# A change to a kernel

A Trainium2 kernel in raw Bass. Each change is traced through the code before it is run; then its result is given, and at the end why.

## The inputs

From the reference program:

~~~python
D_MODEL = 2048
BATCH = 1
SEQ = 512
DEPTH = 1
DEC_BATCH = 8
DEC_SEQ = 1
PAST_LEN = 4096
PAGE_SIZE = 128
SSD_EXPAND = 2
D_INNER = SSD_EXPAND * D_MODEL
SSD_HEADDIM = 64
SSD_HEADS = D_INNER // SSD_HEADDIM
SSD_GROUPS = 8
SSD_STATE = 128
SSD_CONV = 4
SSD_CHUNK = 128
CONV_DIM = D_INNER + 2 * SSD_GROUPS * SSD_STATE
MLP_CHUNK = 128
D_GATE = D_MODEL
MLP_GROUPS = 16
MLP_GROUP_DIM = D_GATE // MLP_GROUPS
PEER_HEADS = 8
PEER_KEYS = 128
PEER_EXPERTS = PEER_KEYS * PEER_KEYS
PEER_DKEY = 256
PEER_TOPK = 16
PEER_BLOCK = 128
DN_ALPHA = (2.0 * DEPTH) ** 0.25
DN_BETA = (8.0 * DEPTH) ** -0.25
LN_EPS = 1e-5
RMS_EPS = 1e-5
D_IN_PROJ = D_INNER + CONV_DIM + SSD_HEADS + 2 * D_GATE + 2 * D_MODEL
IN_SPLITS = (D_INNER, D_INNER + CONV_DIM, D_INNER + CONV_DIM + SSD_HEADS,
             D_INNER + CONV_DIM + SSD_HEADS + 2 * D_GATE)
kernel_name = "hybrid_ssd_chunkmlp_peer_step"
~~~

The reference program's inputs, by name, type and shape:

~~~text
x_prompt: float32 [1, 512, 2048]
x_sample: float32 [8, 1, 2048]
state_conv: float32 [1, 8, 3, 6144]
state_ssm: float32 [1, 8, 64, 64, 128]
w_in: float32 [1, 2048, 18496]
conv_w: float32 [1, 4, 6144]
conv_b: float32 [1, 6144]
dt_bias: float32 [1, 64]
a_log: float32 [1, 64]
d_skip: float32 [1, 64]
ssd_norm_w: float32 [1, 4096]
sgu_ln_g: float32 [1, 2048]
sgu_ln_b: float32 [1, 2048]
sgu_w: float32 [1, 16, 128, 128]
sgu_b: float32 [1, 16, 128]
w_branch_a: float32 [1, 4096, 2048]
w_branch_b: float32 [1, 2048, 2048]
w_out: float32 [1, 2048, 2048]
ln1_g: float32 [1, 2048]
ln1_b: float32 [1, 2048]
peer_wq: float32 [1, 2048, 2048]
peer_keys: float32 [1, 8, 2, 128, 128]
peer_u: float32 [1, 16384, 2048]
peer_v: float32 [1, 16384, 2048]
ln2_g: float32 [1, 2048]
ln2_b: float32 [1, 2048]
~~~

## The kernel

This version passes the check below. Parts that the changes do not touch are left out, as marked.

~~~python
from contextlib import ExitStack, contextmanager
import numpy as np
import concourse.bass as bass
from concourse import mybir
F32 = mybir.dt.float32
FR = mybir.dt.float32r
U32 = mybir.dt.uint32
ALU = mybir.AluOpType
ACT = mybir.ActivationFunctionType
AX_X = mybir.AxisListType.X
P = 128
D = 2048
KB = D // P
TP = 512
NS = 8
T = TP + NS
H2 = T // 2
CH = 4
G = 8
HG = 8
HD = 64
NH = G * HG
GT = HG * HD // P
# ... lines 24 to 27 left out
ALPHA = 2.0 ** 0.25
PH = 8
TOPK = 16
NB = 5
NEG = -3.0e38
WCOLS = KB * P
# ... lines 34 to 50 left out
class Order:
    def __init__(self, eng, sem):
        self.eng, self.sem, self.base, self.n = eng, sem, 0, 0
    def __call__(self, ins):
        ins.then_inc(self.sem, 1)
        self.n += 1
        self.eng.wait_ge(self.sem, self.base + self.n)
    @contextmanager
    def body(self, i, count, per):
        before = self.base + self.n
# ... lines 61 to 69 left out
class Kernel:
    def __init__(self, nc, a, o):
        self.nc, self.a, self.o = nc, a, o
    def sem(self, name):
        handle = self.nc.alloc_semaphore(name=name)
        self.phase_sems.append(handle)
        return handle
    def alone(self, eng):
        key = str(eng.engine)
        if key not in self.ticks:
            self.ticks[key] = self.sem("tick_" + key.split(".")[-1] + str(len(self.nc.allocations)))
        eng.sem_inc(self.ticks[key], 1)
# ... lines 82 to 85 left out
    def load_weight(self, sp, n, j):
        sp.wait_ge(self.w_split, n - 1)
        sp.dma_start(self.w_raw[:, j, :], self.a["w_tiles"][n]).then_inc(self.w_in[j], 16)
    def stream(self, sp, first, total):
        last = first + total == N_TILES
        with sp.Fori(0, total // 2 - (1 if last else 0)) as i:
            for j in range(2):
                self.load_weight(sp, 2 * i + (first + 2 + j), j)
    def hi(self, act, n):
        j, n, half = n
        act.wait_ge(self.w_in[j], half * 16 + 16)
        act.wait_ge(self.gemm_ready, 2 * n + READY0 - 2)
        act.copy(self.wh[:, j, :], self.w_raw[:, j, :]).then_inc(self.w_hi, 1)
    def lo(self, dve, n):
        j, n, half = n
        dve.wait_ge(self.w_hi, n + 1)
        dve.tensor_tensor(self.wl[:, j, :], self.w_raw[:, j, :], self.wh[:, j, :].bitcast(F32),
                          ALU.subtract).then_inc(self.w_split, 1)
# ... lines 104 to 106 left out
    def turns(self, eng, first, total, body):
        last = 1 if first + total == N_TILES else 0
        with eng.Fori(0, total // 2 - last) as i:
# ... lines 110 to 114 left out
    def gemm(self, pe, n, j, pair_ready=None, between=None):
        for h in range(2):
# ... lines 117 to 121 left out
            hs = slice(h * H2, (h + 1) * H2)
            for k in range(KB):
# ... lines 124 to 126 left out
                o = self.bank[h][:, 0:H2]
                pe.matmul(o, self.wh[:, j, ks], self.ah[:, k, hs], start=(k == 0), stop=False)
                pe.matmul(o, self.wh[:, j, ks], self.al[:, k, hs], start=False, stop=False)
                last = pe.matmul(o, self.wl[:, j, ks], self.ah[:, k, hs], start=False, stop=(k == KB - 1))
            last.then_inc(self.gemm_ready, 1)
    def gemms(self, pe, first, total, pair_ready=None, started=False):
# ... lines 133 to 137 left out
        with pe.Fori(0, total // 2 - peel) as i:
            for j in range(2):
                self.gemm(pe, 2 * i + (first + 2 * peel + j), j)
    def build(self):
        nc = self.nc
        self.root = ExitStack()
        self.phase_sems, self.ticks = [], {}
        self.w_in = [nc.alloc_semaphore(name=f"w_in{j}") for j in range(2)]
        self.w_hi, self.w_split, self.gemm_ready, self.gemm_free = (
            nc.alloc_semaphore(name=n) for n in ("w_hi", "w_split", "gemm_ready", "gemm_free"))
        with self.root:
            sb = lambda name, shape, dt=F32: self.root.enter_context(nc.sbuf_tensor(name, shape, dt))
            self.ident = sb("ident", [P, P])
# ... lines 151 to 156 left out
            self.psum = self.root.enter_context(nc.psum_tensor("psum", [P, 8, 512], F32))
            self.bank = [self.psum[:, i, :] for i in range(8)]
            eid, gates = sb("expert", [P, NB, P], U32), sb("gates", [P, NB, P])
            eidT, gatesT = sb("expert_smp", [P, NS], U32), sb("gates_smp", [P, NS])
            htok = sb("shared", [P, NB, D])
            self.shared = htok[:].rearrange("p b d -> p (b d)")
            full = self.shared[:, 0:KB * T].rearrange("p (k t) -> p k t", k=KB)
            with ExitStack() as gemm:
                gs = lambda name, shape, dt=F32: gemm.enter_context(nc.sbuf_tensor(name, shape, dt))
                self.ah, self.al = gs("acts_hi", [P, KB, T], FR), gs("acts_lo", [P, KB, T], FR)
# ... lines 167 to 177 left out
                self.project_out(full, htok)
# ... lines 179 to 181 left out
            self.experts(htok, eid, gates, eidT, gatesT)
    def split_hi(self, act, src, hi_done, ready=None):
        for k in range(KB):
            if ready:
                act.wait_ge(*ready(k))
            act.copy(self.ah[:, k, :], src[:, k, :]).then_inc(hi_done, 1)
    def split_lo(self, dve, src, hi_done, pair_ready, base=0):
        for k in range(KB):
# ... lines 190 to 192 left out
    def tables(self, st, xT):
        nc, a = self.nc, self.a
        tab = st.enter_context(nc.sbuf_tensor("dt_tab", [P, G, 4, CH, HG], F32))
        stab = st.enter_context(nc.sbuf_tensor("dt_smp", [P, G, 2, GT, NS], F32))
        NC = CH * NH
        W = NC + NS
        with ExitStack() as tmp:
            sb = lambda name, shape, dt=F32: tmp.enter_context(nc.sbuf_tensor(name, shape, dt))
            wdt = sb("wdt", [P, KB, NH])
            rows = sb("dt_rows", [P, 2 * NH + 2])
            v = {n: sb("sp_" + n, [P, W]) for n in ("x", "n", "u", "w", "l", "d", "m", "t")}
            dtA, acum, dte = sb("dtA", [P, W]), sb("acum", [P, NC]), sb("dte", [P, NC])
# ... lines 205 to 216 stand in the diff
                    sp.dma_start(xT, a["xT"]).then_inc(x_in, 16)
                    sp.dma_start(wdt[:], a["w_dt"]).then_inc(x_in, 16)
                    for j in range(2):
                        sp.dma_start(self.w_raw[:, j, :], a["w_tiles"][j]).then_inc(self.w_in[j], 16)
                    sp.dma_start(rows[:], a["dt_rows"]).then_inc(in_sem, 16)
                    sp.wait_ge(in_sem, 16)
                @block.gpsimd
                def _(pool):
                    o = Order(pool, pord)
                    pool.memset(self.ident[:], 0.0)
                    pool.memset(self.ones[:], 1.0)
                    pool.memset(self.onesD[:], 1.0 / D)
                    pool.memset(self.onesG[:], 1.0 / (GT * P))
                    o(pool.memset(self.eps[:], EPS))
                    pool.affine_select(out=self.ident[:], in_=self.ident[:], compare_op=ALU.not_equal,
                                       fill=1.0, base=0, pattern=[[1, P]], channel_multiplier=-1)
                    pool.affine_select(out=self.triu[:], in_=self.ones[:], compare_op=ALU.is_ge,
                                       fill=0.0, base=0, pattern=[[1, P]],
                                       channel_multiplier=-1).then_inc(made, 1)
                @block.tensor
# ... lines 237 to 252 stand in the diff
                                  start=True, stop=True).then_inc(sums_done, 1)
                    self.gemm(pe, 0, 0, (split, 0), between=sums)
                    pe.wait_ge(diag_ready, 1)
                    for s in range(2):
                        last = pe.matmul(bcs[s][:, 0:NS * NH], self.ones[0:NH, :],
                                         diag[:, s].rearrange("p b h -> p (b h)"), start=True, stop=True)
                    last.then_inc(spread_done, 1)
                @block.scalar
                def _(act):
# ... lines 262 to 269 stand in the diff
                                   ACT.Exp).then_inc(rate_ready, 1)
                    act.wait_ge(neg_ready, 1)
                    act.activation(v["u"][:], v["n"][:], ACT.Exp).then_inc(u_ready, 1)
                    act.wait_ge(w_ready, 1)
                    act.activation(v["l"][:], v["w"][:], ACT.Ln).then_inc(ln_ready, 1)
                    act.wait_ge(gap_ready, 1)
                    act.activation(dte[:], acum[:], ACT.Exp)
                    act.activation(eA[0:NH, :], dtA[0:NH, NC:W], ACT.Exp).then_inc(decay_ready, 1)
                @block.vector
                def _(dve):
                    o = Order(dve, dord)
# ... lines 281 to 298 stand in the diff
                    o(dve.tensor_scalar(v["d"][:], v["w"][:], -1.0, None, ALU.add))
                    o(dve.tensor_scalar(v["m"][:], v["d"][:], 0.0, None, ALU.is_equal))
                    dve.wait_ge(ln_ready, 1)
                    dve.tensor_tensor(v["l"][:], v["l"][:], v["m"][:], ALU.add)
                    o(dve.tensor_tensor(v["d"][:], v["d"][:], v["m"][:], ALU.add))
                    o(dve.reciprocal(v["t"][:], v["d"][:]))
                    o(dve.tensor_tensor(v["l"][:], v["l"][:], v["t"][:], ALU.mult))
                    o(dve.tensor_tensor(v["l"][:], v["l"][:], v["u"][:], ALU.mult))
                    dt = v["t"]
                    o(dve.scalar_tensor_tensor(out=dt[:], in0=x[:], scalar=0.0, in1=v["l"][:],
                                               op0=ALU.max, op1=ALU.add))
                    dve.wait_ge(rate_ready, 1)
                    o(dve.tensor_scalar(v["w"][:, 0:NH + 1], arow[:], -1.0, None, ALU.mult))
                    dve.tensor_scalar(dtA[0:NH, NC:W], dt[0:NH, NC:W], v["w"][0:NH, NH:NH + 1],
                                      None, ALU.mult)
                    dve.tensor_tensor(dtA[:, 0:NC].rearrange("p (c h) -> p c h", c=CH),
                                      dt[:, 0:NC].rearrange("p (c h) -> p c h", c=CH),
                                      mid(v["w"][:, 0:NH], 1, CH), ALU.mult).then_inc(dtA_ready, 1)
                    dve.wait_ge(sums_done, 1)
                    dve.wait_ge(dtA_ready, 1)
                    o(dve.tensor_copy(v["n"][:, 0:NC], ac[:, 0:NC]))
                    dve.tensor_tensor(acum[:], ac[:, NC:2 * NC], v["n"][:, 0:NC],
                                      ALU.subtract).then_inc(gap_ready, 1)
                    dve.wait_ge(decay_ready, 1)
                    o(dve.tensor_tensor(dte[:], dte[:], dt[:, 0:NC], ALU.mult))
                    for kind, src in enumerate((dt, dte, v["n"], dtA)):
                        for c in range(CH):
                            dve.tensor_copy(tab[:, :, kind, c, :],
                                            src[:, c * NH:(c + 1) * NH].rearrange("p (g h) -> p g h", g=G))
                    for s, src in enumerate((dt[0:NH, NC:W], eA[0:NH, :])):
                        last = dve.tensor_tensor(diag[:, s], mid(self.ident[0:NH, 0:NH], 1, NS),
                                                 bc(src, NH), ALU.mult)
                    last.then_inc(diag_ready, 1)
                    dve.wait_ge(spread_done, 1)
                    for s in range(2):
                        src = bcs[s][:, 0:NS * NH].rearrange("p (b g t w) -> p g t w b", b=NS, g=G, w=2)
# ... lines 335 to 340 left out
    def ssd(self, st, tabs):
# ... lines 342 to 346 left out
        sb = lambda name, shape, dt=F32: st.enter_context(nc.sbuf_tensor(name, shape, dt))
# ... lines 348 to 355 left out
        raw = sb("raw", [P, 2, TP + 3])
        acc = sb("conv_acc", [P, 2, TP + NS])
# ... lines 358 to 361 left out
        bT, cT, xg, yg = region(T), region(T), region(GT, T), region(GT, T)
# ... lines 363 to 373 left out
        gb, tpb, bcb, ab, yb, stb = (self.bank[0:2], self.bank[2], self.bank[3], self.bank[4:6],
                                     self.bank[6], self.bank[7])
        S_ = lambda *names: [self.sem("s_" + n) for n in names]
        gemm_ready, gemm_free = self.gemm_ready, self.gemm_free
        raw_ready, conv_done, silu_done, stored, y_out = S_(
            "raw_ready", "conv_done", "silu_done", "stored", "y_out")
        par_in, conv_in, conv_out = S_("par_in", "conv_in", "conv_out")
        diag_ready, spread_done, spread_read = S_("diag_ready", "spread_done", "spread_read")
# ... lines 382 to 387 left out
        st_in = [self.sem(f"s_st_in{j}") for j in range(2)]
        st_out = [self.sem(f"s_st_out{j}") for j in range(2)]
# ... lines 390 to 392 left out
        with nc.Block() as block:
            @block.sync
            def _(sp):
                self.stream(sp, 0, N_SSD)
            @block.tensor
            def _(pe):
                with pe.Fori(0, G) as g:
                    def project(t):
                        self.gemm(pe, NT * g + t, t % 2)
                    def spread(n):
# ... lines 403 to 408 left out
                        last.then_inc(spread_done, 1)
                    def chunk_a(q):
# ... lines 411 to 415 left out
                        for t in range(GT):
                            pe.transpose(tpb[:, t * P:(t + 1) * P], xg[:, t, s], self.ident[:])
                        pe.transpose(bcb[:, 0:P], bT[:, s], self.ident[:])
# ... lines 419 to 435 left out
                    for t in range(1, CT):
                        project(t)
                        if t in (2, 3):
                            spread(t - 2)
# ... lines 440 to 446 left out
                    for t in range(GT):
                        pe.wait_ge(squared, GT * g + t + 1)
                        for h in range(2):
                            last = pe.matmul(ab[h][:, 0:H2], self.onesG[:], xg[:, t, h * H2:(h + 1) * H2],
# ... lines 451 to 453 left out
            def _(act):
                act.sem_inc(silu_done, 2)
                act.sem_inc(spread_read, 1)
                with act.Fori(0, G) as g:
                    def evac(t):
# ... lines 459 to 461 left out
                        act.copy(r[:, 3:3 + H2], gb[0][:, 0:H2]).then_inc(gemm_free, 1)
                        act.wait_ge(gemm_ready, READY0 + 2 * NT * g + 2 * t + 2)
                        act.copy(r[:, 3 + H2:3 + TP], gb[1][:, 0:TP - H2]).then_inc(raw_ready, 1)
                        act.copy(scv[:, 3, t, :], gb[1][:, TP - H2:H2]).then_inc(gemm_free, 1)
                    def silu(t):
# ... lines 467 to 471 left out
                        act.activation(dst, acc[:, t % 2, :], ACT.Silu,
                                       bias=gpar[:, GP_B + t:GP_B + t + 1]).then_inc(silu_done, 1)
                    def spread_out(n):
                        act.wait_ge(spread_done, 2 * g + n + 1)
                        for h in range(2):
                            last = act.copy((Bb, Cb)[n][:, 4 * h:4 * h + 4, :].rearrange("p a b -> p (a b)"),
# ... lines 478 to 481 left out
                    for t in range(1, CT):
                        self.hi(act, ((t + 1) % 2, NT * g + t + 1, NT // 2 * g + (t + 1) // 2))
# ... lines 484 to 488 left out
                    act.wait_ge(y_out, 16 * g + 16)
                    self.hi(act, (1, NT * g + CT + 1, NT // 2 * g + (CT + 1) // 2))
                    for q in range(CH):
                        def silu_z(h):
                            act.wait_ge(gemm_ready, READY0 + 2 * NT * g + 2 * (CT + q) + 1 + h)
                            act.activation(yg[:, q, h * H2:(h + 1) * H2], gb[h][:, 0:H2],
# ... lines 495 to 504 left out
                        self.hi(act, (t % 2, NT * g + t, NT // 2 * g + t // 2))
# ... lines 506 to 509 left out
                    for h in range(2):
                        last = act.activation(acc[:, 0, h * H2:(h + 1) * H2], ab[h][:, 0:H2], ACT.Sqrt,
# ... lines 512 to 514 left out
            def _(dve):
# ... lines 516 to 518 left out
                dve.sem_inc(conv_done, 2)
                for s in (m_ready, y_done, group_done, prod_read):
                    dve.sem_inc(s, 1)
                with dve.Fori(0, G) as g, o.body(g, G, SSD_DVE):
                    def conv(t):
                        r, ac = raw[:, t % 2, :], acc[:, t % 2, 0:TP]
# ... lines 525 to 536 left out
                        dve.tensor_reduce(acc[:, t % 2, TP:T], sprod[:].rearrange("p r b -> p b r"), AX_X, ALU.add).then_inc(conv_done, 1)
                        dve.wait_ge(conv_done, CT * g + t + 3)
                    def diagonal(n):
                        dve.wait_ge(silu_done, CT * g + n + 3)
                        if n:
                            dve.wait_ge(spread_done, 2 * g + n)
# ... lines 543 to 547 left out
                    def sum_smp(u):
                        dve.wait_ge(prod_ready, NU * g + u + 1)
                        dve.tensor_reduce(ys[:, u // 2, HB * (u % 2):HB * (u % 2) + HB], stmp[:], AX_X,
                                          ALU.add).then_inc(prod_read, 1)
# ... lines 552 to 565 left out
                    dve.wait_ge(spread_done, 2 * g + 2)
# ... lines 567 to 617 left out
                    dve.sem_inc(fin_ready, 1)
# ... lines 619 to 627 left out
            def _(pool):
                o = Order(pool, pord)
                pool.sem_inc(stored, 1)
                pool.dma_start(self.lnp[:], a["ln_cols"]).then_inc(y_out, 16)
                with pool.Fori(0, G) as g, o.body(g, G, SSD_POOL):
# ... lines 633 to 677 left out
                    pool.sem_inc(stored, 1)
                    pool.wait_ge(group_done, g + 2)
                    self.alone(pool)
                    pool.dma_start(self.ys.rearrange("n p t -> p n t")[:, bass.ds(GT * g, GT), :], yg).then_inc(y_out, 16)
                pool.wait_ge(y_out, 16 * G + 16)
# ... lines 683 to 696 left out
    def ln_act(self, act, v, square, root, s):
# ... lines 698 to 706 left out
        last.then_inc(s["root"], 1)
    def ln_dve(self, dve, v, root, g, b, s, after=None):
# ... lines 709 to 715 left out
        dve.wait_ge(s["root"], 1)
        dve.reciprocal(root[:], root[:]).then_inc(s["inv"], 1)
        dve.wait_ge(s["inv"], 1)
        for n in range(FT):
            dve.tensor_tensor(v[:, n, :], v[:, n, :], root[:], ALU.mult).then_inc(s["inv"], 1)
            dve.wait_ge(s["inv"], n + 2)
            dve.tensor_scalar(v[:, n, :], v[:, n, :], g[:, n:n + 1], b[:, n:n + 1],
                              ALU.mult, ALU.add).then_inc(s["normed"], 1)
            if after:
                after(n)
    def ln_sems(self, name):
        return {n: self.sem(f"{name}_{n}") for n in ("in", "mean", "square", "summed", "centred", "root", "inv", "normed")}
    def sgu(self, v):
        nc, a, out = self.nc, self.a, self.o
        with ExitStack() as st:
            sb = lambda name, shape, dt=F32: st.enter_context(nc.sbuf_tensor(name, shape, dt))
            ub = sb("u_gated", [P, 2, T])
            root = sb("v_root", [P, T])
# ... lines 734 to 739 left out
            S_ = lambda *names: [self.sem("g_" + n) for n in names]
            par_in, v_out, masked, staged, turned, tok_ready, mixed, mix_free, gate_done, y_out, ub_free = S_(
# ... lines 742 to 746 left out
            with nc.Block() as block:
                @block.sync
                def _(sp):
                    sp.dma_start(w0[:], a["sgu_first"]).then_inc(par_in, 16)
                    sp.dma_start(ws[:], a["sgu_wT"]).then_inc(par_in, 16)
                    sp.dma_start(bs[:], a["sgu_b"]).then_inc(par_in, 16)
                    self.stream(sp, O_V, 2 * FT)
                @block.gpsimd
                def _(pool):
                    pool.sem_inc(ub_free, 2)
                    pool.wait_ge(ln["normed"], FT)
                    pool.dma_start(out["v_last"], v[:, :, TP - P:T]).then_inc(v_out, 16)
                    with pool.Fori(0, FT // 2) as i:
                        for j in range(2):
# ... lines 761 to 763 left out
                            pool.dma_start(self.ys[n + G * GT], ub[:, j, :]).then_inc(y_out, 16)
                            pool.wait_ge(y_out, 16 * n + 16)
                            pool.sem_inc(ub_free, 1)
                    pool.wait_ge(v_out, 16)
                @block.tensor
                def _(pe):
                    pe.sem_inc(mixed, 1)
                    pe.sem_inc(turned, 1)
# ... lines 772 to 791 left out
                def _(act):
                    def gelu_v(n, j, nxt):
# ... lines 794 to 799 left out
                        act.sem_inc(ln["in"], 1)
                        self.hi(act, nxt)
                    def gelu_u(n, j, nxt):
                        act.wait_ge(ub_free, n + 1)
                        for h in range(2):
# ... lines 805 to 807 left out
                            if h == 0:
                                act.wait_ge(turned, n + 2)
                                act.wait_ge(mixed, n + 1)
                                act.copy(vtok[:].rearrange("p c d -> p (c d)"), tb[:]).then_inc(tok_ready, 1)
# ... lines 812 to 816 left out
                def _(dve):
                    dve.sem_inc(mix_free, 1)
# ... lines 819 to 821 left out
                    def stage(n):
                        dve.wait_ge(turned, n + 1)
                        dve.tensor_copy(vst[:], v[:, n, 0:TP]).then_inc(staged, 1)
# ... lines 825 to 831 left out
                    def gate(n, j, nxt, more=True):
# ... lines 833 to 839 left out
                        dve.tensor_tensor(root[:, 0:TP].rearrange("p (c i) -> p c i", c=CH),
                                          mb.rearrange("p (c i) -> p c i", c=CH),
                                          bs[:, bass.ds(n, 1), :].to_broadcast([P, CH, P]),
                                          ALU.add).then_inc(mix_free, 1)
                        dve.wait_ge(mix_free, n + 2)
                        dve.wait_ge(self.gemm_free, 2 * n + (2 * O_U + 4))
                        dve.tensor_tensor(ub[:, j, :], ub[:, j, :], root[:], ALU.mult).then_inc(gate_done, 1)
# ... lines 847 to 853 left out
    def branches(self, merged):
        nc = self.nc
        with ExitStack() as st:
# ... lines 857 to 860 left out
            S_ = lambda *names: [self.sem("b_" + n) for n in names]
# ... lines 862 to 864 left out
            y_in = [self.sem(f"b_y_in{i}") for i in range(NQ)]
            gate_in = [self.sem(f"b_gate_in{j}") for j in range(2)]
            passes = range(3)
            with nc.Block() as block:
# ... lines 869 to 872 left out
                def _(pool):
# ... lines 874 to 879 left out
                    pool.sem_inc(stage_free, 2)
                    with pool.Fori(0, FT) as i:
                        for j in range(2):
# ... lines 883 to 887 left out
                            pool.sem_inc(stage_free, 1)
                    for p in passes:
                        if p > 0:
                            pool.wait_ge(split, KB * p)
# ... lines 892 to 918 left out
                def _(dve):
                    dve.sem_inc(gate_used, 2)
                    self.turns(dve, O_GATE, 2 * FT, lambda n, j, nxt: self.lo(dve, nxt))
                    for p in passes:
                        self.split_lo(dve, y, hi_done, split, KB * p)
                        first = O_BR + FT * p
                        with dve.Fori(0, FT // 2) as i:
                            for j in range(2):
                                n = 2 * i + j
                                dve.wait_ge(gate_in[j], 16 * i + (8 * FT * p + 16))
                                for h in range(2):
# ... lines 930 to 932 left out
                                    dve.tensor_tensor(m if p == 0 else gate[:, j, s], gate[:, j, s],
                                                      self.bank[h][:, 0:H2], ALU.mult).then_inc(self.gemm_free, 1)
# ... lines 935 to 940 left out
                                else:
                                    dve.sem_inc(gate_used, 1)
                                self.lo(dve, self.next_tile(first, i, j))
    def project_out(self, merged, htok):
        nc = self.nc
        with ExitStack() as st:
            sb = lambda name, shape: st.enter_context(nc.sbuf_tensor(name, shape, F32))
            h = sb("h", [P, KB, T])
            root = sb("h_root", [P, T])
            square = sb("h_square", [P, 2, T])
            S_ = lambda *names: [self.sem("o_" + n) for n in names]
# ... lines 952 to 955 left out
            rows = lambda b: min((b + 1) * P, T) - b * P
            with nc.Block() as block:
                @block.sync
                def _(sp):
                    sp.dma_start(h[:], self.a["xT"]).then_inc(x_in, 16)
# ... lines 961 to 976 left out
                def _(act):
# ... lines 978 to 980 left out
                    for c in range(FT // 4):
                        for k in range(4 * c, 4 * c + 4):
                            act.wait_ge(ln["normed"], k + 1)
                            act.copy(self.ah[:, k, :], h[:, k, :]).then_inc(hi_done, 1)
                        for b in range(NB):
                            m = NB * c + b
                            act.wait_ge(turned, m + 1)
                            act.copy(htok[0:rows(b), b, 512 * c:512 * (c + 1)],
                                     tb[m % 2][0:rows(b), :]).then_inc(turn_read, 1)
                @block.vector
                def _(dve):
                    self.split_lo(dve, merged, hi_done, split)
                    dve.wait_ge(x_in, 16)
                    with dve.Fori(0, FT // 2) as i:
                        for j in range(2):
                            n = 2 * i + j
                            for hf in range(2):
                                m = h[:, n, hf * H2:(hf + 1) * H2]
                                dve.wait_ge(self.gemm_ready, 2 * n + (READY0 + 2 * O_OUT + 1 + hf))
                                dve.scalar_tensor_tensor(out=m, in0=m, scalar=ALPHA, in1=gb[hf][:, 0:H2],
                                                         op0=ALU.mult, op1=ALU.add).then_inc(self.gemm_free, 1)
                            dve.wait_ge(self.gemm_free, 2 * n + (2 * O_OUT + 4))
                            dve.sem_inc(ln["in"], 1)
                            self.lo(dve, self.next_tile(O_OUT, i, j))
                    def lo_h(n):
                        dve.wait_ge(hi_done, KB + n + 1)
# ... lines 1007 to 1013 left out
    def query(self, eid, gates, eidT, gatesT):
        nc, a = self.nc, self.a
        HH = 2 * PH
        with ExitStack() as st:
                sb = lambda name, shape, dt=F32: st.enter_context(nc.sbuf_tensor(name, shape, dt))
                keys = sb("keys", [P, HH, P])
                qb = sb("q", [P, 2, T])
# ... lines 1021 to 1030 left out
                S_ = lambda *names: [self.sem("q_" + n) for n in names]
# ... lines 1032 to 1037 left out
                gb = self.bank[0:2]
                tokens = lambda b: slice(b * P, min((b + 1) * P, T))
                rows = lambda b: min((b + 1) * P, T) - b * P
                with nc.Block() as block:
                    @block.sync
                    def _(sp):
                        sp.dma_start(keys[:], a["keys"]).then_inc(keys_in, 16)
                        self.stream(sp, O_Q, FT)
                    @block.gpsimd
                    def _(pool):
# ... lines 1048 to 1051 left out
                        pool.sem_inc(hot_ready, 1)
                        def decode(h):
# ... lines 1054 to 1057 left out
                            for w in (TOPK // 2, TOPK // 4, TOPK // 8):
                                o(pool.tensor_tensor(hot[:, :, 0:w], hot[:, :, 0:w], hot[:, :, w:2 * w], ALU.add))
                            pool.tensor_tensor(side[:].rearrange("p b s k -> p (b s k)").unsqueeze(2),
                                               hot[:, :, 0:1], hot[:, :, 1:2], ALU.add).then_inc(hot_ready, 1)
                        for j in range(2):
                            self.lo(pool, self.next_tile(O_Q, 0, j))
                        with pool.Fori(0, PH - 2) as h, o.body(h, PH - 2, 4):
                            for j in range(2):
                                self.lo(pool, self.next_tile(O_Q + 2, h, j))
# ... lines 1067 to 1070 left out
                    def _(pe):
                        pe.sem_inc(scored, 2)
                        pe.wait_ge(keys_in, 16)
                        def score(n, j):
                            pe.wait_ge(q_ready, 2 * n + 2)
                            pe.wait_ge(score_read, n + 1)
                            s = self.bank[2 + 2 * j:4 + 2 * j]
# ... lines 1078 to 1084 left out
                        with pe.Fori(0, FT // 2 - 1) as i:
# ... lines 1086 to 1090 left out
                        pe.transpose(self.bank[6][:, 0:NS], number[0:NS, CH, 1:, :].rearrange("p h k -> p (h k)"), self.ident[0:NS, 0:NS])
                        pe.transpose(self.bank[6][:, NS:2 * NS], gates[0:NS, CH, :],
                                     self.ident[0:NS, 0:NS]).then_inc(smp_turned, 1)
                    @block.scalar
                    def _(act):
                        def queries(n, j, nxt):
                            act.wait_ge(scored, n + 1)
                            for h in range(2):
                                act.wait_ge(gemm_ready, 2 * n + (READY0 + 2 * O_Q + 1 + h))
                                act.copy(qb[:, j, h * H2:(h + 1) * H2], gb[h][:, 0:H2]).then_inc(q_ready, 1)
                            act.wait_ge(q_ready, 2 * n + 2)
                            act.sem_inc(gemm_free, 2)
                            if nxt:
                                self.hi(act, nxt)
# ... lines 1105 to 1109 left out
                    def _(dve):
# ... lines 1111 to 1114 left out
                        dve.sem_inc(score_read, 2)
# ... lines 1116 to 1132 left out
                        def numbers(slot):
                            o(dve.scalar_tensor_tensor(out=number[:, :, slot, :], in0=side[:, :, 0, :],
                                                       scalar=float(P), in1=side[:, :, 1, :],
                                                       op0=ALU.mult, op1=ALU.add))
                        with dve.Fori(0, PH) as h, o.body(h, PH, 14):
                            for s in range(2):
                                dve.wait_ge(scored, 2 * h + s + 3)
                                self.alone(dve)
                                bk = self.bank[2 + 2 * s:4 + 2 * s]
                                top16([bk[0][:, b * P:(b + 1) * P] if b < CH else bk[1][0:NS, 0:P] for b in range(NB)],
                                      [work[0:rows(b), b, :] for b in range(NB)],
                                      [tv[0:rows(b), b, s, :] for b in range(NB)],
                                      [ti[0:rows(b), b, s, :] for b in range(NB)]).then_inc(score_read, 1)
                                dve.wait_ge(score_read, 2 * h + s + 3)
                            for b in range(NB):
                                ins = dve.tensor_tensor(cand[:, b].rearrange("p (i j) -> p i j", i=TOPK),
                                                        bc(tv[:, b, 0, :], TOPK), mid(tv[:, b, 1, :], 1, TOPK), ALU.add)
                            after(ins)
                            after(top16([cand[0:rows(b), b, :] for b in range(NB)],
                                        [cand[0:rows(b), b, :] for b in range(NB)],
                                        [bv[0:rows(b), b, :] for b in range(NB)],
                                        [bi[0:rows(b), b, :] for b in range(NB)]))
# ... lines 1155 to 1171 left out
                        for b in range(NB):
                            ins = dve.tensor_reduce(gsum[:, b], gv[:, b], AX_X, ALU.add)
# ... lines 1174 to 1183 left out
                        dve.tensor_copy(eidT[:], self.bank[6][:, 0:NS])
                        o(dve.tensor_copy(gatesT[:], self.bank[6][:, NS:2 * NS]))
    def experts(self, htok, eid, gates, eidT, gatesT):
        nc, a, out = self.nc, self.a, self.o
        NR = 8
        HR = NR // 2
        NJ = P // NR
        with ExitStack() as st:
            sb = lambda name, shape, dt=F32: st.enter_context(nc.sbuf_tensor(name, shape, dt))
            rows = sb("rows", [P, 2 * NR, D])
            urow = [rows[:, i, :] for i in range(NR)]
            vrow = [rows[:, NR + i, :] for i in range(NR)]
            acc = sb("acc", [P, D])
# ... lines 1197 to 1204 left out
            S_ = lambda *names: [self.sem("e_" + n) for n in names]
            u_in = [self.sem(f"e_u{j}") for j in range(NR)]
            v_in = [self.sem(f"e_v{j}") for j in range(NR)]
            (ln2_in, masks, h_spread, smp_dots, smp_gelu, smp_coef, smp_mixed, dot_done, gelu_done, acc_done,
             var_ready, root_ready, y_ready, y_out) = S_(
                "ln2_in", "masks", "h_spread", "smp_dots", "smp_gelu", "smp_coef", "smp_mixed", "dot_done",
                "gelu_done", "acc_done", "var_ready", "root_ready", "y_ready", "y_out")
# ... lines 1212 to 1214 left out
            def norm(dve, o, rows, n):
                x = acc[0:rows, :]
                for c in range(4):
                    ins = dve.bn_stats(stats[0:rows, c, :], x[:, 512 * c:512 * (c + 1)])
                o(ins)
                self.alone(dve)
                dve.bn_aggr(mv[0:rows, :], stats[0:rows]).then_inc(var_ready, 1)
                dve.wait_ge(root_ready, n + 1)
                o(dve.reciprocal(rstd[0:rows, :], rstd[0:rows, :]))
                o(dve.tensor_scalar(x, x, mv[0:rows, 0:1], rstd[0:rows, :], ALU.subtract, ALU.mult))
                o(dve.tensor_tensor(x, x, ln2[0:rows, 0, :], ALU.mult))
                dve.tensor_tensor(x, x, ln2[0:rows, 1, :], ALU.add).then_inc(y_ready, 1)
            with nc.Block() as block:
# ... lines 1228 to 1238 stand in the diff
                    o = Order(pool, pord)
                    pool.memset(sel[:], 0.0)
                    o(pool.memset(onehot[:], 0.0))
                    pool.affine_select(out=sel[:], in_=sel[:], compare_op=ALU.not_equal, fill=1.0, base=0,
                                       pattern=[[1, NS], [0, P]], channel_multiplier=-1)
                    pool.affine_select(out=onehot[:], in_=onehot[:], compare_op=ALU.not_equal, fill=1.0, base=0,
                                       pattern=[[1, NS], [-1, NS]], channel_multiplier=0).then_inc(masks, 1)
                    for b in range(NS):
# ... lines 1247 to 1250 left out
                    with pool.Fori(0, CH) as b:
                        with pool.Fori(0, NJ) as j:
                            it = b * NJ + j
                            for table, slots, sem, idx, free in ((a["peer_u"], urow, u_in, iu, dot_done),
                                                                (a["peer_v"], vrow, v_in, iv, acc_done)):
                                for half in range(2):
                                    s = slice(HR * half, HR * (half + 1))
                                    pool.wait_ge(free, 2 * it + half + 1)
                                    self.alone(pool)
                                    ins = pool.tensor_copy(idx[:, s], eid[:, b, bass.ds(NR * j + HR * half, HR)])
                                    ins.then_inc(qord, 1)
                                    n = (0 if table is a["peer_u"] else 2) + half
                                    pool.wait_ge(qord, 4 * it + n + 1)
                                    self.alone(pool)
                                    for k in range(HR * half, HR * (half + 1)):
                                        gather(pool, slots[k], table, idx[:, k:k + 1]).then_inc(sem[k], 16)
                @block.tensor
                def _(pe):
                    pe.wait_ge(masks, 1)
                    for b in range(NS):
                        if b >= 2:
                            pe.wait_ge(smp_dots, b - 1)
                        for c in range(4):
                            last = pe.matmul(self.bank[4 * (b % 2) + c], sel[:, b, :], htok[0:NS, CH, 512 * c:512 * (c + 1)],
                                             start=True, stop=True)
                        last.then_inc(h_spread, 1)
                    pe.wait_ge(smp_coef, 1)
                    for b in range(NS):
                        pe.wait_ge(v_in[b], 16)
                        for c in range(4):
                            last = pe.matmul(self.bank[4 + c][0:NS, :], coefm[:, b, :],
                                             vrow[b][:, 512 * c:512 * (c + 1)], start=(b == 0), stop=(b == NS - 1))
# ... lines 1283 to 1288 stand in the diff
                        act.wait_ge(var_ready, n + 1)
                        act.activation(rstd[0:rows, :], mv[0:rows, 1:2], ACT.Sqrt,
# ... lines 1291 to 1304 stand in the diff
                    for b in range(NS):
                        dve.wait_ge(u_in[b], 16)
                        dve.wait_ge(h_spread, b + 1)
                        dve.scalar_tensor_tensor(out=urow[b], in0=urow[b], scalar=1.0,
                                                 in1=self.psum[:, 4 * (b % 2):4 * (b % 2) + 4, :].rearrange("p a b -> p (a b)"),
                                                 op0=ALU.mult, op1=ALU.mult,
                                                 accum_out=dots[:, b:b + 1]).then_inc(smp_dots, 1)
                        if b % HR == HR - 1:
                            dve.wait_ge(smp_dots, b + 1)
                            dve.sem_inc(dot_done, 1)
                    dve.wait_ge(masks, 1)
# ... lines 1316 to 1332 stand in the diff
                            it = b * NJ + j
                            for half in range(2):
                                for k in range(HR * half, HR * (half + 1)):
                                    dve.wait_ge(u_in[k], 16 * it + 32)
                                    last = dve.scalar_tensor_tensor(out=urow[k], in0=urow[k], scalar=1.0,
                                                                    in1=htok[:, b, :], op0=ALU.mult, op1=ALU.mult,
                                                                    accum_out=dots[:, k:k + 1])
                                last.then_inc(dot_done, 1)
# ... lines 1341 to 1346 stand in the diff
                                dve.wait_ge(acc_order, NR * it + n + 1)
                                for m, k in enumerate(range(HR * half, HR * (half + 1))):
                                    dve.wait_ge(v_in[k], 16 * it + 32)
                                    ins = dve.scalar_tensor_tensor(out=acc[:], in0=vrow[k], scalar=coef[:, k:k + 1],
                                                                   in1=acc[:], op0=ALU.mult, op1=ALU.add)
                                    if m < HR - 1:
                                        ins.then_inc(acc_order, 1)
                                        dve.wait_ge(acc_order, NR * it + n + m + 2)
# ... lines 1355 to 1361 stand in the diff
    k = Kernel(nc, a, o)
    k.ys = nc.dram_tensor("branch_acts", [G * GT + FT, P, T], F32).ap()
    k.gates_dram = nc.dram_tensor("branch_gates", [2 * FT, P, T], F32).ap()
    k.build()
OUTPUTS = {
    "y_prompt": (CH, P, D), "y_sample": (NS, D),
    "conv_prompt": (G, P, CT, 3), "ssm_prompt": (G, P, HG * HD), "v_last": (P, FT, P + NS),
    "conv_sample": (G, P, 3, CT, NS), "ssm_sample": (NS, NH, HD, NST),
}
def conv_layout(w):
    rows, inner = w.shape[0], G * GT * P
    x = w[:, :inner].reshape(rows, G, GT, P)
    b = w[:, inner:inner + G * P].reshape(rows, G, 1, P)
    c = w[:, inner + G * P:].reshape(rows, G, 1, P)
    return np.concatenate([b, c, x], 2).transpose(1, 3, 2, 0)
def conv_unlayout(y):
    rows = y.shape[3]
    y = y.transpose(3, 0, 2, 1)
    return np.concatenate([y[:, :, 2:].reshape(rows, -1), y[:, :, 0].reshape(rows, -1), y[:, :, 1].reshape(rows, -1)], 1)
def weight_tiles(i):
# ... lines 1382 to 1384 left out
    u0 = c0 + gn + NH
# ... lines 1386 to 1402 left out
    for n, (w, r, c) in enumerate(cols):
        out[n].reshape(P, KB, P)[:] = w[r:r + D, c:c + P].reshape(KB, P, P).transpose(1, 0, 2)
    return out
def kernel(**inputs):
# ... lines 1407 to 1410 left out
    cols = lambda v: v.reshape(FT, P).T
    dt0 = 2 * G * GT * P + 2 * G * NST
    wdt = i["w_in"][0][:, dt0:dt0 + NH]
# ... lines 1414 to 1417 left out
    arrays = {
        "w_tiles": weight_tiles(i),
        "xT": x.T.reshape(KB, P, T).transpose(1, 0, 2),
        "w_dt": wdt.reshape(KB, P, NH).transpose(1, 0, 2),
# ... lines 1422 to 1444 left out
    ssm_p = r["ssm_prompt"].reshape(G, NST, HG, HD).transpose(0, 2, 3, 1).reshape(1, 1, NH, HD, NST)
    v = r["v_last"].transpose(2, 1, 0).reshape(P + NS, D)
    return (r["y_prompt"].reshape(1, TP, D), r["y_sample"].reshape(NS, 1, D),
# ... lines 1448 to 1450 left out
~~~

## The check

Each version is built for the chip and then run in the instruction-level simulator with its race detector on. The run must end, and the outputs must be finite and agree with the reference within bounds. A version can fail by a data race, a semaphore race, a deadlock, NaN or inf, wrong values, a read of memory that it has not written, or a refusal by the build. The simulator fills memory that was never written with NaN and refuses most reads of bytes that still belong to an earlier tile.

## Change 1, to the kernel above

~~~diff
--- before.py
+++ after.py
@@ -205,12 +205,14 @@
             arow = sb("arow", [P, NH + 1])
             diag = sb("dt_diag", [NH, 2, NS, NH])
             eA = sb("smp_eA", [P, NS])
+            dts = sb("dt_by_head", [NH, T])
             in_sem, x_in, made, dord, pord = (self.sem("t_" + n) for n in ("in", "x_in", "made", "dve", "pool"))
-            proj_done, sums_done, spread_done = (self.sem("t_" + n) for n in ("proj", "sums", "spread"))
+            head_done, head_copied, proj_done, sums_done, spread_done = (
+                self.sem("t_" + n) for n in ("head", "head_copied", "proj", "sums", "spread"))
             rate_ready, u_ready, ln_ready, decay_ready = (self.sem("t_" + n) for n in ("rate", "u", "ln", "decay"))
             neg_ready, w_ready, dtA_ready, gap_ready, diag_ready, hi_done, split = (
                 self.sem("t_" + n) for n in ("neg", "w", "dtA", "gap", "diag", "x_hi", "x_split"))
-            dtp, sps, ac, bcs = self.bank[5], self.bank[6], self.bank[2], self.bank[3:5]
+            dth, dtp, ac, bcs = self.bank[5:7], self.bank[7], self.bank[2], self.bank[3:5]
             with nc.Block() as block:
                 @block.sync
                 def _(sp):
@@ -237,16 +239,18 @@
                 def _(pe):
                     pe.sem_inc(self.gemm_ready, READY0)
                     pe.wait_ge(x_in, 32)
+                    for h in range(2):
+                        for k in range(KB):
+                            last = pe.matmul(dth[h][0:NH, 0:H2], wdt[:, k, :], xT[:, k, h * H2:(h + 1) * H2],
+                                             start=(k == 0), stop=(k == KB - 1))
+                        last.then_inc(head_done, 1)
+                    pe.wait_ge(made, 1)
+                    pe.wait_ge(head_copied, 2)
                     for c in range(CH):
-                        for k in range(KB):
-                            pe.matmul(dtp[:, c * NH:(c + 1) * NH], xT[:, k, c * P:(c + 1) * P],
-                                      wdt[:, k, :], start=(k == 0), stop=(k == KB - 1))
-                    for k in range(KB):
-                        last = pe.matmul(sps[0:NH, 0:NS], wdt[:, k, :], xT[:, k, TP:T],
-                                         start=(k == 0), stop=(k == KB - 1))
+                        last = pe.transpose(dtp[:, c * NH:(c + 1) * NH], dts[:, c * P:(c + 1) * P],
+                                            self.ident[0:NH, 0:NH])
                     last.then_inc(proj_done, 1)
                     def sums():
-                        pe.wait_ge(made, 1)
                         pe.wait_ge(dtA_ready, 1)
                         pe.matmul(ac[:, 0:NC], self.triu[:], dtA[:, 0:NC], start=True, stop=True)
                         pe.matmul(ac[:, NC:2 * NC], self.ones[:], dtA[:, 0:NC],
@@ -262,8 +266,11 @@
                     act.sem_inc(self.gemm_free, 2)
                     act.wait_ge(x_in, 32)
                     self.split_hi(act, xT, hi_done)
-                    for j in range(2):
-                        self.hi(act, (j, j, 0))
+                    self.hi(act, (0, 0, 0))
+                    for h in range(2):
+                        act.wait_ge(head_done, h + 1)
+                        act.copy(dts[:, h * H2:(h + 1) * H2], dth[h][0:NH, 0:H2]).then_inc(head_copied, 1)
+                    self.hi(act, (1, 1, 0))
                     act.wait_ge(in_sem, 16)
                     act.activation(arow[:, 0:NH], rows[:, NH:2 * NH], ACT.Exp)
                     act.activation(arow[:, NH:NH + 1], rows[:, 2 * NH + 1:2 * NH + 2],
@@ -281,18 +288,18 @@
                     x = v["x"]
                     o(dve.memset(x[:], 0.0))
                     self.split_lo(dve, xT, hi_done, split)
-                    for j in range(2):
-                        self.lo(dve, (j, j, 0))
+                    self.lo(dve, (0, 0, 0))
                     dve.wait_ge(split, KB)
                     dve.wait_ge(proj_done, 1)
                     dve.wait_ge(in_sem, 16)
                     dve.tensor_tensor(x[:, 0:NC].rearrange("p (c h) -> p c h", c=CH),
                                       dtp[:, 0:NC].rearrange("p (c h) -> p c h", c=CH),
                                       mid(rows[:, 0:NH], 1, CH), ALU.add)
-                    o(dve.tensor_scalar(x[0:NH, NC:W], sps[0:NH, 0:NS], rows[0:NH, 2 * NH:2 * NH + 1],
+                    o(dve.tensor_scalar(x[0:NH, NC:W], dts[:, TP:T], rows[0:NH, 2 * NH:2 * NH + 1],
                                         None, ALU.add))
                     dve.scalar_tensor_tensor(out=v["n"][:], in0=x[:], scalar=-1.0, in1=x[:],
                                              op0=ALU.mult, op1=ALU.min).then_inc(neg_ready, 1)
+                    self.lo(dve, (1, 1, 0))
                     dve.wait_ge(u_ready, 1)
                     dve.tensor_scalar(v["w"][:], v["u"][:], 1.0, None, ALU.add).then_inc(w_ready, 1)
                     dve.wait_ge(w_ready, 1)
@@ -1228,11 +1235,11 @@
                 @block.sync
                 def _(sp):
                     sp.dma_start(ln2[:], a["ln2_rows"]).then_inc(ln2_in, 16)
-                    sp.wait_ge(y_ready, 1)
+                    with sp.Fori(0, CH) as b:
+                        sp.wait_ge(y_ready, b + 1)
+                        sp.dma_start(out["y_prompt"][b], acc[:]).then_inc(y_out, 16)
+                    sp.wait_ge(y_ready, CH + 1)
                     sp.dma_start(out["y_sample"], acc[0:NS, :]).then_inc(y_out, 16)
-                    with sp.Fori(0, CH) as b:
-                        sp.wait_ge(y_ready, b + 2)
-                        sp.dma_start(out["y_prompt"][b], acc[:]).then_inc(y_out, 16)
                     sp.wait_ge(y_out, 16 * (CH + 1))
                 @block.gpsimd
                 def _(pool):
@@ -1283,6 +1290,8 @@
                         if b == HR - 1:
                             last.then_inc(acc_done, 1)
                     last.then_inc(smp_mixed, 1)
+                    pe.wait_ge(smp_mixed, 1)
+                    pe.sem_inc(acc_done, 1)
                 @block.scalar
                 def _(act):
                     def root(rows, n):
@@ -1291,14 +1300,14 @@
                                        bias=self.eps[0:rows, :]).then_inc(root_ready, 1)
                     act.wait_ge(smp_dots, NS)
                     act.activation(ge[:], dots[:], ACT.Gelu).then_inc(smp_gelu, 1)
-                    root(NS, 0)
                     with act.Fori(0, CH) as b:
                         with act.Fori(0, NJ) as j:
                             for half in range(2):
                                 s = slice(HR * half, HR * (half + 1))
                                 act.wait_ge(dot_done, 2 * (b * NJ + j) + half + 3)
                                 act.activation(ge[:, s], dots[:, s], ACT.Gelu).then_inc(gelu_done, 1)
-                        root(P, b + 1)
+                        root(P, b)
+                    root(NS, CH)
                 @block.vector
                 def _(dve):
                     o = Order(dve, dord)
@@ -1316,17 +1325,10 @@
                     dve.wait_ge(smp_gelu, 1)
                     o(dve.tensor_tensor(coef[:], ge[:], gatesT[:], ALU.mult))
                     dve.tensor_tensor(coefm[:], onehot[:], bc(coef[:], NS), ALU.mult).then_inc(smp_coef, 1)
-                    dve.wait_ge(smp_mixed, 1)
-                    dve.sem_inc(acc_done, 1)
-                    o(dve.scalar_tensor_tensor(out=acc[0:NS, :], in0=htok[0:NS, CH, :], scalar=ALPHA,
-                                               in1=self.psum[0:NS, 4:8, :].rearrange("p a b -> p (a b)"),
-                                               op0=ALU.mult, op1=ALU.add))
                     dve.wait_ge(ln2_in, 16)
-                    norm(dve, o, NS, 0)
                     lo = Order(dve, lord)
                     acc_order = self.sem("e_acc_order")
                     with dve.Fori(0, CH) as b, lo.body(b, CH, 5):
-                        dve.wait_ge(y_out, 16 * b + 16)
                         lo(dve.tensor_scalar(acc[:], htok[:, b, :], ALPHA, None, ALU.mult))
                         self.alone(dve)
                         with dve.Fori(0, NJ) as j:
@@ -1341,6 +1343,7 @@
                             for half in range(2):
                                 s = slice(HR * half, HR * (half + 1))
                                 dve.wait_ge(gelu_done, 2 * it + half + 1)
+                                dve.wait_ge(acc_done, 2 * it + half + 2)
                                 dve.tensor_tensor(coef[:, s], ge[:, s], gates[:, b, bass.ds(NR * j + HR * half, HR)],
                                                   ALU.mult).then_inc(acc_order, 1)
                                 n = (HR) * half
@@ -1355,7 +1358,13 @@
                                     else:
                                         ins.then_inc(acc_done, 1)
                                         dve.wait_ge(acc_done, 2 * it + half + 3)
-                        norm(dve, lo, P, b + 1)
+                        norm(dve, lo, P, b)
+                        dve.wait_ge(y_out, 16 * b + 16)
+                    dve.wait_ge(smp_mixed, 1)
+                    o(dve.scalar_tensor_tensor(out=acc[0:NS, :], in0=htok[0:NS, CH, :], scalar=ALPHA,
+                                               in1=self.psum[0:NS, 4:8, :].rearrange("p a b -> p (a b)"),
+                                               op0=ALU.mult, op1=ALU.add))
+                    norm(dve, o, NS, CH)
 def build_program(nc, arrays, outputs):
     a = {n: nc.dram_tensor("in_" + n, v.shape, F32, kind="ExternalInput").ap() for n, v in arrays.items()}
     o = {n: nc.dram_tensor("out_" + n, shape, F32, kind="ExternalOutput").ap() for n, shape in outputs.items()}
~~~

### Trace

1. The hunks in order.
- Hunk 1: new SBUF `dts` [64, 520]; new semaphores `head_done` and `head_copied`; `dth` = banks 5 and 6, `dtp` = bank 7; `sps` goes.
- Hunk 2 (PE): head-major projection into `dth`, four transposes into `dtp`; `wait_ge(made, 1)` moves earlier.
- Hunk 3 (ACT): `hi` of tile 0, two copies into `dts`, then `hi` of tile 1.
- Hunk 4 (DVE): the sample part reads `dts[:, TP:T]`; `lo` of tile 1 moves behind `neg_ready`.
- Hunk 5 (SP): prompt stores first, sample store last.
- Hunk 6 (PE): waits `smp_mixed`, then increments `acc_done`.
- Hunk 7 (ACT): `root(P, b)` in the loop, `root(NS, CH)` after it.
- Hunk 8 (DVE): sample tail removed before the loop, with its `smp_mixed` wait, its `acc_done` increment and the top `y_out` wait.
- Hunk 9: new `acc_done` wait before `coef`.
- Hunk 10: `norm(dve, lo, P, b)`, the `y_out` wait, and the sample tail after the loop.

2. Projection shapes. `wdt[:, k, :]` is [128, 64] stationary and `xT[:, k, h * H2:(h + 1) * H2]` is [128, 260] moving, so the output is [64, 260], which is 1040 bytes in one bank. h=0 covers columns 0..259, h=1 covers 260..519. Start is at k=0 and stop at k=15, one group per bank, so no other group's start clears its bits. PE waits `x_in` 32, the total of the two loads of `xT` and `wdt`.

3. Transposes. c=0 reads `dts` columns 0..127; c=2 reads 256..383, which spans both copies; c=3 reads 384..511. `pe.wait_ge(head_copied, 2)` covers both. Input [64, 128] with identity [64, 64] gives [128, 64] in bank 7 at columns 64c, ending at 256. All are fp32, and nothing accumulates. A start flag on each clears bits and not data, as the Trainium skill's PSUM page states, so earlier columns survive.

4. Is `ident` complete at the transposes? `made` sits on the second `affine_select`, which follows the one that writes `ident` on Pool. Each Q7 core finishes its share in sequence, and the `made` instruction completes only when all eight have finished. The `ident` shares are therefore done at `made` = 1. The memsets before it are closed by `o(pool.memset(self.eps[:], EPS))`. The later `triu` and `ones` reads in `sums` inherit the wait, which comes earlier in PE's stream.

5. Bank conflicts. ACT copies bank 5 after `head_done` 1 while PE may write bank 6; banks differ. ACT reads bank 6 after `head_done` 2. PE then writes bank 7; DVE reads it after `proj_done`. The gemm uses banks 0 and 1, `ac` bank 2, `bcs` banks 3 and 4. None overlaps the new set.

6. DVE's read of `dts[:, TP:T]`: written by ACT's h=1 copy, which raises `head_copied` to 2, which PE awaits before the transposes that lead to `proj_done`, which DVE awaits. The operand is [64, 8] at partition 0, equal to `x[0:NH, NC:W]` and to the 64-partition scalar from `rows`. Legal and ordered.

7. Cycle in the reordered prologue? ACT: splits, `hi` 0 waits `w_in[0]` 16 and `gemm_ready` READY0-2; the copies wait only on PE's head matmuls; `hi` 1 waits `gemm_ready` READY0, supplied by PE's first instruction. DVE: `lo` 0 needs `w_hi` 1, then `proj_done`; after `neg_ready`, `lo` 1 needs `w_hi` 2, which ACT reaches without anything from DVE. Then `u_ready` follows `neg_ready`. PE's first gemm is on tile 0 with the splits; its gemm wait lines are left out, but that tile's `lo` precedes DVE's `proj_done` wait. `sums` needs `dtA_ready`, and DVE reaches it without `sums_done`. No cycle.

8. `lo` 1 reads `w_raw` slot 1: the next writer printed is the SSD stream, where tile 3 waits `w_split` 2. `w_hi` and `w_split` keep one incrementing engine each, in tile sequence. The moved instruction does not touch `v` buffers or the `o` count.

9. Space: `dts` adds 2080 bytes per partition. Large parts are `shared` 40960, activations 66560, weights 49152, gate and expert buffers about 5200, tables 6144 and temporaries about 20600; with constants of a few KiB this is near 195 KB against about 212,800. Not close to 5 KiB.

10. `acc_done`, by value. PE's b=3 matmul gives 1. The b=7 group gives `smp_mixed`; PE waits for it, then makes `acc_done` 2. Matmuls complete in program order per the Trainium skill's TensorE page, so 1 precedes 2. Could DVE's first increment overtake PE's second? At it=0, half=0 the new wait asks for 0+0+2 = 2 before any accumulation, so DVE's increment is the third. Half 1 asks 3; it=5, half=0 asks 12, which is 2 plus ten DVE increments; it=63, half=1 asks 129 and then ends at 130. Every value has one possible source.

11. Pool's v gathers at it=0 wait 1 and 2: slots 0..3 are freed after PE's b=3 and slots 4..7 after b=7. Their increments reach `v_in[k]` only after PE passed its 16 for those k. DVE expects 32. Consistent.

12. With the early `smp_mixed` wait gone, what can DVE touch while PE works? `acc` has no other user before the first store. `urow` and `dots` are not PE inputs in the mixing; ACT's sample read of `dots` is behind `smp_gelu`. `coef` is overwritten only after `acc_done` 2, which implies `smp_coef`, hence completion of the `coefm` instruction that read it. `coefm` is not rewritten. ACT overwrites `ge` only after `dot_done` 3, later than DVE's ordered read.

13. Norm counts. b=0: `var_ready` 1, ACT waits b+1 = 1, `root_ready` 1, DVE waits 1, `y_ready` 1. b=3: all 4. Sample: ACT waits 5, DVE waits 5, `y_ready` 5, SP waits CH+1 = 5. The `lo` count per trip is one scale plus four in `norm`, matching 5. `o` continues outside the loop, with none of its calls inside.

14. `acc` reuse. b=0: SP stores at `y_ready` 1, `y_out` 16, DVE waits 16 before trip 1. b=3 waits 64, so the sample write to `acc[0:NS]` follows the last prompt store. SP's final wait is 80, five stores. Only one store is in flight at a time, so completion counts do not mix.

15. Do banks 4..7 live to the end? PE's last matmul there is the sample group; no printed instruction writes PSUM in the prompt loop, and Pool's gathers cannot. `htok[0:NS, CH, :]` is only read. The final operation has one PSUM input and one SBUF input. `mv`, `rstd` and `stats` are free after trip 3's ordered uses and the `root_ready` handshake.

16. Weighing: no fault is found on the printed lines. The riskiest new access is the handover of `acc_done` between PE and DVE, closed by `dve.wait_ge(acc_done, 2 * it + half + 2)`; next is the long life of banks 4..7. Residual doubt lies in the left-out gemm waits and `alone`. The forecast is a pass.

Verdict before the run: it passes the check (chance of passing: 88 in 100).

### Result

The version passed the check.

## Why change 1 passed

A near version failed with a semaphore race:

~~~text
SemaphoreRace: DVE (I-8951) increments semaphore 131:e_acc_done from 2 to 3 and is not ordered after Pool (I-8687)'s wait for it >= 2, which can be met by PE (I-8792) (incremented it to 2) and also by this update: on hardware the wait may pass after either.
~~~

From that version to this one:

~~~diff
--- before.py
+++ after.py
@@ -1344,4 +1344,5 @@
                                 s = slice(HR * half, HR * (half + 1))
                                 dve.wait_ge(gelu_done, 2 * it + half + 1)
+                                dve.wait_ge(acc_done, 2 * it + half + 2)
                                 dve.tensor_tensor(coef[:, s], ge[:, s], gates[:, b, bass.ds(NR * j + HR * half, HR)],
                                                   ALU.mult).then_inc(acc_order, 1)
~~~

The fragile place is the handover of `acc_done` from PE to DVE. The change moves the second increment to PE (`pe.wait_ge(smp_mixed, 1)`, `pe.sem_inc(acc_done, 1)`). It also removes DVE's own `dve.sem_inc(acc_done, 1)` and moves `dve.wait_ge(smp_mixed, 1)` from before the prompt loop to after it. In front of the loop that wait had ordered DVE behind the sample mixing.

In the first trip DVE's half 0 needs, of the v rows, only `v_in[0]` to `v_in[3]` at 32. Pool issues those gathers once `acc_done` is 1. Nothing in that path needs PE's second increment, nor Pool's wait for 2 before slots 4 to 7. DVE's first increment could then come second and release Pool while PE still reads those rows.

`dve.wait_ge(acc_done, 2 * it + half + 2)` asks for 2 there, so DVE's increment can only make 3. Pool's wait for 2 then has PE's update as its one source.

The near version differs by that line alone. Its message names the same events: DVE's increment from 2 to 3, Pool's wait for 2, PE's update to 2. The rule, that a wait must not be meetable by different unordered increments, comes from the message; the counts come from the code.

The trace in hindsight. The forecast was right, by the right cause. Step 10 decided it: it asked whether DVE's increment could overtake PE's second and closed this with the new wait. Its values recount correctly: 2, 3, 12, 129, and 130 at the end.

Step 8 is false in "`w_hi` and `w_split` keep one incrementing engine each". In `query`, `self.lo(pool, ...)` makes Pool increment `w_split` too. The words hold for the `tables` block, where the moved `lo` stands, but not for the whole kernel.

Step 7 rested on left-out waits in `gemm`; the pass settles that doubt, and the one about `alone`, for the simulator. Behaviour on a chip is not run.

To carry over. When an increment of a shared semaphore moves to another engine, check for every wait on it whether the other engine's next increment could arrive first and meet the wait in place of the moved one; if so, that increment must be ordered after the moved one or after the wait, even where the totals agree.
